# A change to a kernel

A Trainium2 kernel in Tile. Each change is traced through the code before it is run; then its result is given, and at the end why.

## The inputs

From the reference program:

~~~python
D_MODEL = 1024
BATCH = 1
SEQ = 1024
DEPTH = 2
F32 = jnp.float32
GDN_HEADS = 6
GDN_DK = 64
GDN_DV = 64
GDN_CONV = 5
GDN_CHUNK = 64
GDN_QK_W = GDN_HEADS * GDN_DK
GDN_W = GDN_HEADS * GDN_DV
GDN_QKV_W = 2 * GDN_QK_W + GDN_W
MLA_HEADS = 6
MLA_NOPE = 64
MLA_ROPE = 32
MLA_V = 64
MLA_Q_RANK = 192
MLA_KV_RANK = 128
MLA_QBLOCK = 128
ROPE_THETA = 10000.0
MLA_W = MLA_HEADS * MLA_V
RWKV_HEADS = 4
RWKV_HD = 64
RWKV_DECAY_LORA = 64
RWKV_ICLR_LORA = 64
RWKV_W = RWKV_HEADS * RWKV_HD
RWKV_SHIFT_W = 3 * RWKV_W + RWKV_DECAY_LORA + RWKV_ICLR_LORA
RWKV_LN_EPS = 64e-5
D_MIX = GDN_W + MLA_W + RWKV_W
NORM_EPS = 1e-6
N_IN = sum(width for _, width in IN_LAYOUT)
DEPTH_2 = 1
N_META = 16
D_CONV = D_MODEL
CONV_WIDTH = 31
HG_HEADS = 8
HG_DK = 128
HG_DV = D_MODEL // HG_HEADS
D_HK = HG_HEADS * HG_DK
D_HV = HG_HEADS * HG_DV
CHUNK = 64
EPS = 1e-6
SPLIT_SIZES = (D_CONV, D_CONV, D_CONV, D_HK, D_HK, D_HV, D_HV, D_MODEL, D_MODEL)
_first_inputs = second_inputs
def setup_inputs(seed=0):
    out = dict(first_inputs(seed))
    for name, value in second_inputs(seed + 1).items():
        if name != "x":
            out[name + "_2"] = value
    return out
def setup_inputs(seed=0):
    import zlib
    import numpy as np
    out = dict(_drawn_inputs(seed))
    spreads = {}
    factors = {'gdn_norm_g': 3.007,
     'mla_q_norm_g': 8.0,
     'mla_kv_norm_g': 8.0,
     'rwkv_k_k': 3.812,
     'rwkv_k_a': 3.398,
     'rwkv_ln_g': 4.195,
     'rwkv_ln_b': 3.82}
    for name, (base, spread) in spreads.items():
        noise = np.random.default_rng([zlib.crc32(name.encode()), seed]).standard_normal(out[name].shape)
        drawn = base * np.exp(spread * noise) if base else spread * noise
        out[name] = jnp.asarray(drawn.astype(out[name].dtype))
    for name, factor in factors.items():
        out[name] = (out[name] * factor).astype(out[name].dtype)
    return out
~~~

## The kernel

This version passes the check below. Parts that the changes do not touch are left out, as marked.

~~~python
# ... lines 1 to 3 stand in the diff
import concourse.bacc as bacc
import concourse.bass as bass
import concourse.tile as tile
from concourse import mybir
from concourse._compat import with_exitstack
from concourse.bass_utils import run_bass_kernel_spmd
F32 = mybir.dt.float32
F32R = mybir.dt.float32r
I32 = mybir.dt.int32
AF = mybir.ActivationFunctionType
ALU = mybir.AluOpType
AX = mybir.AxisListType
# ... lines 16 to 22 stand in the diff
HALVES = [slice(0, 512), slice(512, 1024)]
def constants():
    cols, at = [], {}
    def put(name, a):
        a = np.asarray(a, np.float32)
        if a.shape[0] < 128:
            a = np.concatenate([a, np.zeros((128 - a.shape[0], a.shape[1]), np.float32)])
        at[name] = (sum(c.shape[1] for c in cols), a.shape[1])
        cols.append(a)
    i64 = np.arange(64)
    le = (i64[:, None] <= i64[None, :]).astype(np.float32)
    gt = (i64[:, None] > i64[None, :]).astype(np.float32)
    z = np.zeros((64, 64), np.float32)
    put("ident", np.eye(128))
    put("eye2", np.concatenate([np.eye(64)] * 2))
    put("bones", np.kron(np.eye(2), np.ones((64, 64))))
    put("ones", np.ones((128, 128)))
    put("eps6s", np.full((128, 128), 1e-6))
    put("trif", np.block([[le, z], [z, le.T]]))
    put("mseg", np.block([[gt, z], [z, gt.T]]))
    put("tri", np.concatenate([le, le.T]))
    lt = gt.T
    part = np.zeros((128, 2))
    part[64:76, 0] = 1
    part[76:88, 1] = 1
    put("rowsel", part)
    put("eps6", np.full((128, 1), 1e-6))
    put("lnq", np.full((128, 1), math.log(0.125)))
    put("zero", np.zeros((128, 1)))
    put("one", np.ones((128, 1)))
    put("eps12", np.full((128, 1), 1e-12))
    put("epsr", np.full((128, 1), 64e-5))
    inv = (np.float32(10000.0) ** (-np.arange(16, dtype=np.float32) / np.float32(16))).astype(np.float32)
    fr = np.zeros((128, 2), np.float32)
    fr[64:80, 0] = fr[80:96, 0] = inv
    fr[64:80, 1], fr[80:96, 1] = -1, 1
    put("freq", fr)
    put("rwf", np.block([[le, lt], [le, lt]]))
    put("rwb", np.block([[le.T, gt], [le.T, gt]]))
    s_, t_ = np.arange(32)[:, None], np.arange(32)[None, :]
    fm = [np.eye(32)]
    for lv in (1, 2, 4, 8, 16):
        fm.append(((s_ // (2 * lv)) == (t_ // (2 * lv))) & ((s_ // lv) % 2 == 0) & ((t_ // lv) % 2 == 1))
    put("fine", np.tile(np.concatenate([m.astype(np.float32) for m in fm], 1), (4, 1)))
    return np.ascontiguousarray(np.concatenate(cols, 1)), at
CONST, CAT = constants()
def reset_mask(k, pool, n, first, step, dt=mybir.dt.bfloat16, tag="rm"):
    m = pool.tile([128, n], dt, tag=tag, name=k.name("rm"))
    k.nc.gpsimd.memset(m, 1.0)
    k.nc.gpsimd.memset(m[:, 0:1], 0.0)
    k.nc.gpsimd.memset(m[:, first::step], 0.0)
    return m
class K:
    def __init__(self, tc, ctx):
        self.tc, self.nc, self.ctx = tc, tc.nc, ctx
        self.n, self.csts = 0, {}
    def pool(self, name, bufs=1, **kw):
        return self.ctx.enter_context(self.tc.tile_pool(name=name, bufs=bufs, **kw))
    def c(self, name):
        a, n = CAT[name]
        t, first = self.csts["rw" if name in ("rwf", "rwb") else name if name == "fine" else ""]
        return t[:, a - first : a - first + n]
    def constants(self, pool, part, first, last):
        a, b = CAT[first][0], sum(CAT[last])
        t = pool.tile([128, b - a], F32, name=self.name("cst"))
        self.nc.sync.dma_start(t, self.cst_d[:, a:b])
        self.csts[part] = (t, a)
    def psum(self, ex, **banks):
        return [
            ex.enter_context(self.tc.tile_pool(name=self.name(nm), bufs=b, space=PSUM, reuse_waits="tile"))
            for nm, b in banks.items()
        ]
    def name(self, s):
        self.n += 1
        return f"{s}_{self.n}"
def b3(ap, n):
    return ap.unsqueeze(2).broadcast_to([ap.shape[0], ap.shape[1], n])
def rsqrt_to(k, out, src, bias_eps, bias_ln="zero", scale=1.0):
    nc = k.nc
    nc.scalar.activation(out, src, AF.Ln, bias=k.c(bias_eps), scale=scale)
    nc.scalar.activation(out, out, AF.Exp, bias=k.c(bias_ln), scale=-0.5)
def gdn_prep(k, misc, prm, eg_dram):
# ... lines 105 to 126 left out
    ps = k.ps.tile([128, 512], F32, tag="mm", name=k.name("ps"))
# ... lines 128 to 144 left out
    for i, m in enumerate(("trif", "mseg", "bones")):
# ... lines 146 to 158 left out
def gdn_front(k, hp, raw, prm, decays, eg_dram):
# ... lines 160 to 175 left out
        for sl in HALVES:
# ... lines 177 to 182 left out
    yield
# ... lines 184 to 193 left out
    def transposed(x, name):
        out = halves_of(g, n(name))
        for b in range(2):
# ... lines 197 to 201 left out
            for d, h in enumerate(dh):
# ... lines 203 to 218 left out
        ps = k.ps.tile([128, 512], F32, tag="mm", name=n("ps"))
        nc.tensor.matmul(ps, lhsT=k.c("mseg"), rhs=gt.rearrange("p n i -> p (n i)"), start=True, stop=True)
# ... lines 221 to 223 left out
    yield
    am = g.tile([128, 32, CH], F32, tag="b8", name=n("am"))
    for b in range(2):
# ... lines 227 to 230 left out
        for z in range(2):
            ps = k.ps.tile([128, 2, 4, CH], F32, tag="mm", name=n("ps"))
            for w, x in enumerate((kv, qv)):
# ... lines 234 to 237 left out
            for w in range(2):
                for a in range(2):
                    for d, (pv, av) in enumerate(blocks):
# ... lines 241 to 243 left out
    yield
# ... lines 245 to 259 left out
    yield
# ... lines 261 to 274 left out
        ps = k.ps.tile([128, 512], F32, tag="mm", name=n("ps"))
# ... lines 276 to 282 left out
        ps = k.ps.tile([128, 512], F32, tag="mm", name=n("ps"))
# ... lines 284 to 310 left out
    yield dict(u=vt, wt=gk, kd=kd, pt=pt, qg=q2, ge=ge)
def gdn_scan(k, hp, F, prm, y_out):
# ... lines 313 to 318 left out
        ps = k.pso.tile([128, 512], F32, tag="o", name=n("pso"))
# ... lines 320 to 331 left out
    for s in range(NST):
        after = (s + 1) % NST
# ... lines 334 to 353 left out
        if s in (9, 11):
            y.append(g.tile([128, 512], F32, tag="fx", name=n("y")))
# ... lines 356 to 360 left out
    for x in y:
        sq = g.tile([128, T + 4] if tag == "pad" else [128, 512], F32, tag=tag, name=n("sq"))[:, :512]
        nc.scalar.activation(sq, x, AF.Square)
        ps = k.pss.tile([128, 512], F32, tag="sc", name=n("ps"))
        nc.tensor.matmul(ps, lhsT=k.c("bones"), rhs=sq, start=True, stop=True)
        nc.scalar.activation(sq, ps, AF.Ln, bias=k.c("eps6"), scale=1.0 / 64)
        sqs.append(sq)
    for sl, x, sq in zip(HALVES, y, sqs):
# ... lines 369 to 415 left out
    for sl in HALVES:
# ... lines 417 to 421 left out
    for ps, sl in zip(pss, HALVES):
        nc.tensor.matmul(ps, lhsT=k.c("bones"), rhs=sq[:, sl], start=True, stop=True)
    for ps, sl in zip(pss, HALVES):
# ... lines 425 to 438 left out
def rwkv_early(k, gi, d, F, prm, P, w2a2, E):
# ... lines 440 to 453 left out
    for sl in HALVES:
        pss = [k.rx.tile([128, 512], F32, tag="mm", name=n("ps")) for _ in range(2)]
        for ps, h in zip(pss, (slice(0, 64), slice(64, 128))):
# ... lines 457 to 459 left out
        yield
# ... lines 461 to 471 left out
    for sl in HALVES:
# ... lines 473 to 489 left out
        for sl in HALVES:
# ... lines 491 to 499 left out
    for b in range(4):
        pss = [k.rx.tile([128, 512], F32, tag="mm", name=n("ps")) for _ in range(2)]
        for j in range(4):
            c = b * 4 + j
            for z, ps in enumerate(pss):
                h = slice(z * 64, z * 64 + 64)
                nc.tensor.matmul(ps[:, j * 128 : j * 128 + 128], lhsT=kbf[h, c], rhs=rkf[h, c], start=True, stop=True)
        for z, ps in enumerate(pss):
# ... lines 508 to 511 left out
            yield
# ... lines 513 to 520 left out
def rwkv_late(k, d, v_, E):
# ... lines 522 to 531 left out
    for b in range(4):
        ps = psum()
# ... lines 534 to 541 left out
        yield
    for b in range(4):
        cs = slice(b * 4, b * 4 + 4)
        ps = psum()
# ... lines 546 to 548 left out
        ps = psum()
# ... lines 550 to 552 left out
        yield
# ... lines 554 to 565 left out
    for b in range(2):
        ns = slice(b * 16, b * 16 + 16)
        ps = psum()
# ... lines 569 to 574 left out
        ps = psum()
# ... lines 576 to 581 left out
        yield
    for b in range(2):
        bs = slice(b * 8, b * 8 + 8)
        for z in range(2):
# ... lines 586 to 599 left out
            yield
        for what in range(3):
# ... lines 602 to 614 left out
            yield
def rwkv_scan(k, d, E, ys):
# ... lines 617 to 620 left out
    for s in range(1, NST - 1):
        ps = k.rx.tile([128, 512], F32, tag="mm", name=n("psg"))
# ... lines 623 to 625 left out
        yield
    for b in range(2):
        ps = k.rx.tile([128, 512], F32, tag="mm", name=n("psy"))
        last = 6 if d == 1 and b == 1 else 7
        for own in (True, False):
            for j in range(8):
                c = b * 8 + j
                s = c if d == 0 else 15 - c
                for i, z in enumerate(zr):
# ... lines 635 to 637 left out
                    elif s:
# ... lines 639 to 644 left out
        yield
# ... lines 646 to 656 left out
    for ps, sl in zip(pss, HALVES):
        nc.tensor.matmul(ps, lhsT=k.c("bones"), rhs=ys[:, sl], start=True, stop=True)
    sq = g.tile([128, T + 2], F32, tag="t4", name=n("sq"))[:, :T]
    for ps, sl in zip(pss, HALVES):
# ... lines 661 to 663 left out
    for sl in HALVES:
# ... lines 665 to 702 left out
def mla(k, pool, raw, prm, wuq, wukv, cs_d, y_out):
# ... lines 704 to 716 left out
    for sl in HALVES:
# ... lines 718 to 720 left out
    for sl in HALVES:
# ... lines 722 to 725 left out
        ps = k.mS.tile([128, 512], F32, tag="S", name=n("ps"))
        yield nc.tensor.matmul(ps, lhsT=k.c("ones"), rhs=s0, start=True, stop=False)
        yield nc.tensor.matmul(ps, lhsT=k.c("ones")[lo], rhs=s1[lo], start=False, stop=True)
# ... lines 729 to 733 left out
        ps = k.mS.tile([128, 512], F32, tag="S", name=n("ps"))
        yield nc.tensor.matmul(ps, lhsT=k.c("ones"), rhs=s0, start=True, stop=True)
        rsqrt_to(k, s0, ps, "eps6", scale=1.0 / 128)
        nc.vector.scalar_tensor_tensor(ckv[:, sl], ckv[:, sl], prm("kvng"), s0, op0=ALU.mult, op1=ALU.mult)
    for hp in range(3):
# ... lines 739 to 746 left out
        for b in range(2):
            ps = k.mT.tile([128, 512], F32, tag="T", name=n("ps"))
            for j in range(4):
                t = b * 4 + j
                yield nc.tensor.matmul(ps[:, j * 128 : j * 128 + 128], lhsT=ckv[:, t * 128 : t * 128 + 128], rhs=wv, start=True, stop=True)
# ... lines 752 to 757 left out
        def values(z, tp, p):
# ... lines 759 to 762 left out
            for b in range(4):
                ps = k.mT.tile([128, 512], F32, tag="T", name=n("ps"))
                for j in range(2):
                    kt = b * 2 + j
                    for i in range(2):
                        c = j * 256 + i * 128
                        yield nc.tensor.transpose(ps[:, c : c + 128], p[i][kt // 4][:, (kt % 4) * 128 : (kt % 4) * 128 + 128], k.c("ident"))
# ... lines 770 to 772 left out
                for j in range(2):
# ... lines 774 to 776 left out
                    for i, (o, l, r) in enumerate(two[::-1] if kt == 7 else two):
                        yield nc.tensor.matmul(o, lhsT=l, rhs=r[:, c], start=kt + i == 0, stop=kt + i == 8)
# ... lines 779 to 782 left out
        def queries(z, hf):
            sl = HALVES[hf]
            ps = k.mS.tile([128, 512], F32, tag="S", name=n("ps"))
            yield nc.tensor.matmul(ps[0:96], lhsT=wa[:, z * 96 : z * 96 + 96], rhs=cq0[:, sl], start=True, stop=False)
            yield nc.tensor.matmul(ps[0:96], lhsT=wb[:, z * 96 : z * 96 + 96], rhs=mc[lo, sl], start=False, stop=True)
# ... lines 788 to 790 left out
        before = ()
        yield from queries(0, 0)
        for z in range(2):
            for sl in HALVES:
                ps = k.mS.tile([128, 512], F32, tag="S", name=n("ps"))
                yield nc.tensor.matmul(ps[lo], lhsT=wk[:, z * 128 : z * 128 + 64], rhs=ckv[:, sl], start=True, stop=True)
                nc.scalar.activation(kh[lo, sl], ps[lo], AF.Copy)
                nc.vector.tensor_tensor(kl[lo, sl], ps[lo], kh[lo, sl].bitcast(F32), op=ALU.subtract)
            sums = g.tile([128, 8, 2], F32, tag="sums", name=n("sums"))
            for hf, sl in enumerate(HALVES):
                for tp in range(2):
                    if tp == 1 and z + hf < 2:
                        yield from queries(z + hf, 1 - hf)
                    pp = []
                    for i in range(2):
                        t = hf * 4 + tp * 2 + i
                        ts = slice(t * 128, t * 128 + 128)
                        pss = [k.mS.tile([128, 512], F32, tag="S", name=n("pss")) for _ in range(2)]
                        m = g.tile([128, 3], F32, tag="m", name=n("m"))
                        for h, ks in enumerate(HALVES):
                            for c, (qx, kx) in enumerate(((qh, kh), (qh, kl), (ql, kh))):
                                yield nc.tensor.matmul(pss[h], lhsT=qx[:, ts], rhs=kx[:, ks], start=c == 0, stop=c == 2)
                            nc.vector.reduce_max(m[:, h : h + 1], pss[h], axis=AX.X)
                        nc.vector.tensor_scalar(m[:, 2:3], m[:, 0:1], m[:, 1:2], -SCALE, op0=ALU.max, op1=ALU.mult)
                        p = [g.tile([128, 512], F32, tag="p", name=n("p")) for _ in range(2)]
                        for h in range(2):
                            nc.scalar.activation(p[h], pss[h], AF.Exp, bias=m[:, 2:3], scale=SCALE, accum_out=sums[:, t, h : h + 1])
                        pp.append(p)
                    yield from before
                    before = values(z, hf * 2 + tp, pp)
            nc.vector.tensor_tensor(rs[:, :, z], sums[:, :, 0], sums[:, :, 1], op=ALU.add)
        yield from before
        nc.vector.reciprocal(rs, rs)
        for b, sl in enumerate(HALVES):
            rr = g.tile([128, 4, 2, 64], F32, tag="p", name=n("rr"))
            nc.gpsimd.tensor_copy(rr, rs[:, b * 4 : b * 4 + 4].unsqueeze(3).broadcast_to([128, 4, 2, 64]))
            ps = k.mT.tile([128, 512], F32, tag="T", name=n("ps"))
            for j in range(4):
                yield nc.tensor.transpose(ps[:, j * 128 : j * 128 + 128], rr[:, j].rearrange("p h e -> p (h e)"), k.c("ident"))
            nc.vector.tensor_tensor(y[:, sl], y[:, sl], ps, op=ALU.mult)
        nc.sync.dma_start(y_out[hp], y)
def split_hi_lo(k, hi, lo, src, hi_eng="act", lo_eng="pool"):
    nc = k.nc
    if hi_eng == "act":
        first = nc.scalar.activation(hi, src, AF.Copy)
    else:
        first = getattr(nc, hi_eng).tensor_copy(hi, src)
    e = nc.gpsimd if lo_eng == "pool" else nc.vector
    e.tensor_tensor(lo, src, hi.bitcast(F32), op=ALU.subtract)
    return first
class Weight:
    def __init__(self, k, wsrc):
        self.k, self.src, self.parts, self.at = k, wsrc, [], {}
    def load(self, c):
        self.raw = self.k.wp.tile([128, 4, 128], F32, tag="wr", name=self.k.name("wr"))
        self.k.nc.sync.dma_start(self.raw, self.src[:, c * 4 : c * 4 + 4])
    def split(self, after=None):
        k = self.k
        p = [k.wp.tile([128, 4, 128], F32R, tag=t, name=k.name(t)) for t in ("wh", "wl")]
        first = split_hi_lo(k, *p, self.raw)
        if after is not None:
            k.tc.add_manual_dep(first.ins, after.ins.name, SYNC, reason="after the load")
        self.parts.append(p)
    def __call__(self, a):
        return lambda i: self.parts[i // 4][a][:, i % 4]
SYNC = mybir.DependencyInfo(mybir.DependencyClass.Sync, mybir.DependencyReason.DATA)
def product(k, ps, w, x, sl):
    nc = k.nc
    for i in range(8):
        for a, b in ((0, 0), (0, 1), (1, 0)):
            yield nc.tensor.matmul(ps, lhsT=w(a)(i), rhs=x[b](i)[:, sl], start=i == 0 and a == b, stop=i == 7 and a == 1)
def dense_steps(k, jobs, pieces=HALVES, wait=False):
    jobs = iter(jobs)
    def take():
        j = next(jobs, None)
        return j and (j, Weight(k, j[0]))
    cur = take()
    for c in range(2):
        cur[1].load(c)
        cur[1].split()
    while cur:
        (_, x, evac), w = cur
        nxt = take()
        if nxt:
            nxt[1].load(0)
        j, m = 0, 24 * len(pieces)
        for hf, sl in enumerate(pieces):
            ps = k.psd.tile([128, 512], F32, tag="d", name=k.name("psd"))[:, : sl.stop - sl.start]
            for ins in product(k, ps, w, x, sl):
                yield ins
                j += 1
                if nxt and j == 12:
                    nxt[1].split(ins if wait else None)
                    nxt[1].load(1)
                elif nxt and j == m - 10:
                    nxt[1].split(ins if wait else None)
            evac(hf, sl, ps)
        cur = nxt
def run(steps):
    for _ in steps:
# ... lines 891 to 914 stand in the diff
        self.acc = pool.tile([128, T], F32, tag=tag, name=k.name("acc"))
        self.seen = set()
    def add(self, x, sl, g=None):
        nc, a = self.k.nc, self.acc[:, sl]
        first = (sl.start, sl.stop) not in self.seen
        self.seen.add((sl.start, sl.stop))
        if self.sq_tag:
            sq = a
            if not first:
                sq = self.pool.tile([128, 512], F32, tag=self.sq_tag, name=self.k.name("sq"))[:, : sl.stop - sl.start]
            nc.scalar.activation(sq, x, AF.Square, scale=1.0 if g is None else g)
            x = sq
        elif first:
            self.eng.tensor_copy(a, x)
        if not first:
            self.eng.tensor_tensor(a, a, x, op=ALU.add)
    def rows(self, ps, sl, start=True, stop=True, by="ones"):
        self.k.nc.tensor.matmul(ps, lhsT=self.k.c(by), rhs=self.acc[:, sl], start=start, stop=stop)
class Stream:
    def __init__(self, k, g=None):
        self.k, self.g, self.ctx = k, g, ExitStack()
        pool = self.ctx.enter_context(k.tc.tile_pool(name=k.name("xs"), bufs=1, side="right", reuse_waits="tile"))
        self.pool = Tagged(pool, dict(x=8, a1=1, a2=1, sq=2, r=2, nt=4))
        self.x = []
        self.s1 = Sums(k, self.pool, "a1", "sq", k.nc.gpsimd if g is not None else None)
        self.s2 = None if g is None else Sums(k, self.pool, "a2", "sq")
    def tile(self):
        t = self.pool.tile([128, T], F32, tag="x", name=self.k.name("x"))
        self.x.append(t)
        return t
    def done(self, i, sl):
        x = self.x[i][:, sl]
        if self.s2:
            self.s2.add(x, sl, self.g[:, i : i + 1])
        self.s1.add(x, sl)
    def split_norm(self, gcols, dst):
        k, nc = self.k, self.k.nc
        rs = []
        for sl in HALVES:
            ps = k.ps.tile([128, 512], F32, tag="mm", name=k.name("ps"))
            if self.s2:
                self.s2.rows(ps, sl, stop=False)
                self.s1.rows(ps, sl, start=False, by="eps6s")
            else:
                self.s1.rows(ps, sl)
            r = self.pool.tile([128, 512], F32, tag="r", name=k.name("r"))
            nc.scalar.activation(r, ps, AF.Ln, bias=k.c("eps12" if self.s2 else "eps6"), scale=1.0 / 1024)
            rs.append(r)
        for r in rs:
            nc.scalar.activation(r, r, AF.Exp, scale=-0.5)
        for r, sl in zip(rs, HALVES):
            for i in range(8):
                t = self.pool.tile([128, 512], F32, tag="nt", name=k.name("nt"))
                nc.vector.scalar_tensor_tensor(t, self.x[i][:, sl], gcols[:, i : i + 1], r, op0=ALU.mult, op1=ALU.mult)
                split_hi_lo(k, *dst(i, sl), t, lo_eng="pool" if i % 2 else "dve")
    def norm(self, gcols, out):
        k, nc = self.k, self.k.nc
        rs = []
        for sl in HALVES:
            ps = k.ps.tile([128, 512], F32, tag="mm", name=k.name("ps"))
            self.s1.rows(ps, sl)
            r = self.pool.tile([128, 512], F32, tag="r", name=k.name("r"))
            nc.scalar.activation(r, ps, AF.Ln, bias=k.c("eps6"), scale=1.0 / 1024)
            rs.append(r)
        for r in rs:
            nc.scalar.activation(r, r, AF.Exp, scale=-0.5)
        for r, sl in zip(rs, HALVES):
            for i in range(8):
                x = self.x[i][:, sl]
                nc.vector.scalar_tensor_tensor(x, x, gcols[:, i : i + 1], r, op0=ALU.mult, op1=ALU.mult)
                out(i, sl)
    def close(self):
        self.ctx.close()
NM = 16
T2 = T + NM
P3 = [slice(0, 352), slice(352, 696), slice(696, 1040)]
P2 = [slice(16, 528), slice(528, 1040)]
NCK = 8
def conv31(eng, out, pad, w, bias):
    eng.tensor_scalar(out, pad[:, 0:T], w[:, 0:1], bias, op0=ALU.mult, op1=ALU.add)
    for j in range(1, 31):
        eng.scalar_tensor_tensor(out, pad[:, j : j + T], w[:, j : j + 1], out, op0=ALU.mult, op1=ALU.add)
def hgrn_head(k, h, w4, hh, hl, prm, lbp, out_d):
# ... lines 998 to 1032 left out
        ps = k.ps.tile([128, 512], F32, tag="mm", name=n("ps"))
# ... lines 1034 to 1043 left out
    for li, lv in enumerate((0, 1, 2, 4, 8, 16, 32, 64)):
# ... lines 1045 to 1076 left out
        elif lv == 32:
# ... lines 1078 to 1096 left out
    S = g.tile([128, 128], F32, tag="S", name=n("S"))
    nc.scalar.activation(S, pk[:, 0:128], AF.Copy)
    for bk in range(2):
        po = k.pso.tile([128, 512], F32, tag="o", name=n("po"))
        for j in range(4):
# ... lines 1102 to 1104 left out
            nc.tensor.matmul(oc, lhsT=S, rhs=qe[:, c * 128 : c * 128 + 128], start=False, stop=True)
            if c < NCK - 1:
                pk = k.ps.tile([128, 512], F32, tag="mm", name=n("pk"))
                nc.tensor.matmul(pk[:, 0:128], lhsT=kt[:, c], rhs=vt[:, c], start=True, stop=True)
                S2 = g.tile([128, 128], F32, tag="S", name=n("S"))
                nc.vector.scalar_tensor_tensor(S2, S, el[:, c : c + 1], pk[:, 0:128], op0=ALU.mult, op1=ALU.add)
                S = S2
        sl = slice(bk * 512, bk * 512 + 512)
# ... lines 1113 to 1115 left out
        ps = k.ps.tile([128, 512], F32, tag="mm", name=n("ps"))
        nc.tensor.matmul(ps, lhsT=k.c("ones"), rhs=sq, start=True, stop=True)
# ... lines 1118 to 1121 left out
def second(k, xs, prm_d, prm_at, fng, meta, w_in, w_conv, w_rec, w_out, cw, out):
    tc, nc = k.tc, k.nc
    n = k.name
    with ExitStack() as lx:
# ... lines 1126 to 1150 left out
        with ExitStack() as hx:
# ... lines 1152 to 1173 left out
            with tc.tile_pool(name=n("w2"), bufs=1, reuse_waits="tile") as wpool, \
                    tc.tile_pool(name=n("hg"), bufs=1, reuse_waits="tile") as g:
                k.wp = Tagged(wpool, dict(wr=1, wh=3, wl=3, st=2))
                k.g = Tagged(g, dict(ug=2, pad=2, cw=2, ls=1, q=1, sg=1, f=1, vi=1, b=1, kk=1, vt=1, kt=1, qe=1, el=1, acc=1, d=2, o=1, S=2, sq=1))
                k.attn = []
                for i in range(2):
                    t = g.tile([128, NCK, 128], F32, name=n("attn"))
                    nc.gpsimd.memset(t, 0.0)
                    k.attn.append(t)
                cs, pads = {}, {}
                def spill(i, dst):
                    def evac(j, sl, ps):
                        st = k.wp.tile([128, 512], F32, tag="st", name=n("st"))
                        nc.scalar.activation(st, ps, AF.Sigmoid)
                        nc.sync.dma_start(dst[:, j * 512 : j * 512 + 512], st)
                    dense(k, w_in[i], hh, hl, evac, P2)
# ... lines 1190 to 1228 left out
                def gate_z(i):
                    nc.scalar.activation(cs[i], cs[i], AF.Silu, bias=pf("lnb")[:, i : i + 1])
                    def evac(j, sl, ps):
                        st = k.wp.tile([128, 512], F32, tag="st", name=n("st"))
                        nc.scalar.activation(st, ps, AF.Silu)
                        c = cs[i][:, j * 512 : j * 512 + 512]
                        nc.gpsimd.tensor_tensor(c, c, st, op=ALU.mult)
                    dense(k, w_in[16 + i], hh, hl, evac, P2)
# ... lines 1237 to 1251 left out
        with tc.tile_pool(name=n("fin"), bufs=1, reuse_waits="tile") as g, ExitStack() as px:
# ... lines 1253 to 1256 left out
            def split_all(get):
                his, los = [], []
                for i in range(8):
# ... lines 1260 to 1264 left out
                    his.append(hi)
                    los.append(lo)
# ... lines 1267 to 1273 left out
            def job1(i):
                t = cp.tile([128, T], F32, tag="c", name=n("mg"))
                z = load(sm[i])
                mg.append(t)
                return w_conv[i], hl1, lambda j, sl, ps: nc.vector.tensor_tensor(t[:, sl], ps, z[:, sl], op=ALU.mult)
            run(dense_steps(k, map(job1, range(8))))
            hl2 = split_all(lambda i: load(rd[i]))
            def job2(i):
                z = load(sr[i])
                def evac(j, sl, ps):
                    nc.vector.tensor_tensor(z[:, sl], ps, z[:, sl], op=ALU.mult)
                    nc.gpsimd.tensor_tensor(mg[i][:, sl], mg[i][:, sl], z[:, sl], op=ALU.add)
                return w_rec[i], hl2, evac
            run(dense_steps(k, map(job2, range(8))))
            hl3 = split_all(lambda i: mg[i])
            def job3(i):
                x = xs.tile()
                nc.sync.dma_start(x, xr[i])
                def evac(j, sl, ps):
                    nc.vector.tensor_tensor(x[:, sl], x[:, sl], ps, op=ALU.add)
                    xs.done(i, sl)
                return w_out[i], hl3, evac
            run(dense_steps(k, map(job3, range(8))))
            xs.norm(pf("fg"), lambda i, sl: nc.sync.dma_start(out[i][:, sl], xs.x[i][:, sl]))
            xs.close()
def lay_prm2(inp):
    q = lambda x: inp[x + "_2"]
    out, at = [], {}
    for nm, v in (("ng", q("norm_g")[0]), ("cb", q("conv_b")[0]), ("lng", q("ln_g")[0]), ("lnb", q("ln_b")[0]),
# ... lines 1303 to 1305 left out
        out.append(v.reshape(8, 128).T)
# ... lines 1307 to 1317 left out
def lay_prm1(inp, L):
    q = lambda x: inp[x][L]
    out, at = [], {}
    def put(nm, a):
        a = np.asarray(a, np.float32)
        if a.shape[0] < 128:
            a = np.concatenate([a, np.zeros((128 - a.shape[0], a.shape[1]), np.float32)])
        at[nm] = (sum(c.shape[1] for c in out), a.shape[1])
        out.append(a)
    def rows(v, base):
        a = np.zeros((128, 1), np.float32)
        a[base : base + v.size, 0] = v.reshape(-1)
        return a
    put("ng", q("norm_g").reshape(8, 128).T)
    cw = q("gdn_conv")
    put("cw", np.concatenate([cw[:, a * 384 + hp * 128 : a * 384 + hp * 128 + 128].T for hp in range(3) for a in range(3)], 1))
    put("dtb", rows(q("gdn_dt_bias"), 64))
    put("alog", rows(q("gdn_a_log"), 64))
    put("gng", np.tile(q("gdn_norm_g"), 2)[:, None])
    put("qng", np.stack([q("mla_q_norm_g")[:128], np.concatenate([q("mla_q_norm_g")[128:], np.zeros(64, np.float32)])], 1))
    put("kvng", q("mla_kv_norm_g")[:, None])
    def tiles7(m):
        return np.stack([m[768:896]] + [m[a * 256 + g * 128 : a * 256 + g * 128 + 128] for g in range(2) for a in range(3)], 1)
    put("mu0", tiles7(q("rwkv_mu")[0]))
    put("mu1", tiles7(q("rwkv_mu")[1]))
    put("w0", q("rwkv_w0").reshape(4, 128).T)
    put("a0", q("rwkv_a0").reshape(4, 128).T)
    for x in ("k_k", "k_a", "r_k", "ln_g", "ln_b"):
        put(x, q("rwkv_" + x).reshape(2, 128).T)
    w2 = np.concatenate([q("rwkv_w2").transpose(1, 0, 2), q("rwkv_a2").transpose(1, 0, 2)], 0).reshape(128, 512)
    put("w2a2", w2)
    return np.ascontiguousarray(np.concatenate(out, 1)), at
def cols1():
    off, at = 0, {}
    for nm, w in (("gate", 1024), ("q", 384), ("k", 384), ("v", 384), ("a", 12), ("b", 12), ("cq", 192), ("ckv", 128),
                  ("kr", 32), ("r", 256), ("rk", 256), ("rv", 256), ("wd", 64), ("ad", 64)):
        at[nm] = off
        off += w
    r = lambda nm, a, n: list(range(at[nm] + a, at[nm] + a + n))
    c = r("cq", 128, 64) + r("a", 0, 12) + r("b", 0, 12) + [-1] * 8 + r("kr", 0, 32)
    for hp in range(3):
        for nm in "qkv":
            c += r(nm, hp * 128, 128)
    c += r("wd", 0, 64) + r("ad", 0, 64)
    for g in range(2):
        for nm in ("r", "rk", "rv"):
            c += r(nm, g * 128, 128)
    c += r("cq", 0, 128) + r("ckv", 0, 128)
    c += r("gate", 0, 1024)
    return np.array(c)
TI = dict(misc=0, gdn=1, wdad=10, rw=11, cq0=17, ckv=18, gate=19)
def lay_w(w, cols=None):
    if cols is not None:
        z = np.concatenate([w, np.zeros((w.shape[0], 1), w.dtype)], 1)
        w = z[:, cols]
    n = w.shape[1] // 128
    return np.ascontiguousarray(w.reshape(8, 128, n, 128).transpose(2, 1, 0, 3))
def layer(k, L, xs, x_in, x_out, prm_d, prm_at, w_in, w_out, wuq, wukv, cs, next_g):
    tc, nc = k.tc, k.nc
    n = k.name
    with ExitStack() as lx:
        pool = lambda nm, **kw: lx.enter_context(tc.tile_pool(name=n(nm), bufs=1, reuse_waits="tile", **kw))
        lp = pool("lp")
        k.small = lp
        npr = prm_at["w2a2"][0]
        prm = lp.tile([128, npr], F32, tag="prm", name=n("prm"))
        nc.sync.dma_start(prm, prm_d[:, :npr])
        pf = lambda nm: prm[:, prm_at[nm][0] : prm_at[nm][0] + prm_at[nm][1]]
        dp = pool("dp", space=DRAM)
        proj = [dp.tile([128, T], F32, name=n("proj")) for _ in range(NT1)]
        ys = [dp.tile([128, T], F32, name=n("yd")) for _ in range(8)]
        eg = dp.tile([12, T], F32, name=n("eg"))
        with ExitStack() as hx:
            k.pss, k.pso, k.ps, k.psd = k.psum(hx, pss=1, pso=1, ps=3, psd=2)
            hp_ = hx.enter_context(tc.tile_pool(name=n("h"), bufs=1, reuse_waits="tile"))
            hh = hp_.tile([128, 8, T], F32R, name=n("hh"))
            hl = hp_.tile([128, 8, T], F32R, name=n("hl"))
            xs.split_norm(pf("ng"), lambda i, sl: (hh[:, i, sl], hl[:, i, sl]))
            xs.close()
            with ExitStack() as gx:
                wpool = gx.enter_context(tc.tile_pool(name=n("w"), bufs=1, reuse_waits="tile"))
                k.wp = Tagged(wpool, dict(wr=1, wh=3, wl=3, st=1))
                def job(i):
                    def evac(hf, sl, ps):
                        st = k.wp.tile([128, 512], F32, tag="st", name=n("st"))[:, : sl.stop - sl.start]
                        nc.scalar.activation(st, ps, AF.Silu if i >= TI["gate"] else AF.Copy)
# ... lines 1404 to 1410 stand in the diff
                    fronts = [gdn_front(k, hp, [proj[1 + 3 * hp + a] for a in range(3)], pf, decays, eg) for hp in range(3)]
                    next(fronts[0])
                    misc = k.g.tile([128, T], F32, tag="b4", name=n("misc"))
                    nc.sync.dma_start(misc, proj[0])
                    decays.extend(gdn_prep(k, misc, pf, eg))
# ... lines 1416 to 1425 stand in the diff
            k.g = Tagged(rp, RWKV_BUFS, {x: r2 for x in ("ga", "gb", "vz", "lan", "xl", "lt")})
            k.rm = reset_mask(k, rp, T, 0, CH)
            k.constants(rp, "rw", "rwf", "rwb")
            P = rwkv_prep(k, proj[TI["wdad"]], pf)
            w2a2 = rp.tile([128, 2, 256], F32, name=n("w2a2"))
            nc.sync.dma_start(w2a2.rearrange("p d c -> p (d c)"), prm_d[:, npr:])
            steps = mla(k, mp, [proj[0], proj[TI["cq0"]], proj[TI["ckv"]]], pf, wuq, wukv, cs, ys[3:6])
            Fs, Es, yts = {}, {}, {}
            def part(x):
                w, u = x[0], int(x[1])
                gi, d = u // 2, u % 2
                if w == "F":
                    Fs[u] = rwkv_features(k, u, [proj[TI["rw"] + 3 * u + a] for a in range(3)], pf, P)
                elif w == "V":
                    Fs[u]["v"] = load_shifted(k, proj[TI["rw"] + 3 * u + 2], pf, 3 + 3 * u, P["c0"], "f4")
                elif w == "E":
                    Es[u] = {}
                    yield from rwkv_early(k, gi, d, Fs[gi], pf, P, w2a2, Es[u])
                elif w == "L":
                    yield from rwkv_late(k, d, Fs[gi]["v"], Es[u])
                elif w == "S":
                    if d == 0:
                        yts[gi] = k.g.tile([128, T], F32, tag="f4", name=n("ys"))
                    yield from rwkv_scan(k, d, Es[u], yts[gi])
                elif w == "O":
                    rwkv_finish(k, u, Fs[u], pf, P, yts[u], ys[6 + u])
            for x in SEQ_B.split():
                weave([(int(p[2:] or 1), part(p)) for p in x.split("+")], steps)
            run(steps)
        xs = Stream(k, next_g)
        with tc.tile_pool(name=n("o"), bufs=1, reuse_waits="tile") as g, ExitStack() as px:
            (k.psd,) = k.psum(px, psd=4)
            k.wp = Tagged(g, dict(wr=2, wh=4, wl=4, y=2, sg=2, mh=8, ml=8))
            mh, ml = [], []
            for i in range(8):
                y, sg = (k.wp.tile([128, T], F32, tag=t, name=n(t)) for t in ("y", "sg"))
                nc.sync.dma_start(y, ys[i])
                nc.sync.dma_start(sg, proj[TI["gate"] + i])
                nc.vector.tensor_tensor(y, y, sg, op=ALU.mult)
                h, l = (k.wp.tile([128, T], F32R, tag=t, name=n(t)) for t in ("mh", "ml"))
                for sl in HALVES:
                    split_hi_lo(k, h[:, sl], l[:, sl], y[:, sl], lo_eng="pool" if i % 2 else "dve")
                mh.append(h)
                ml.append(l)
            def job(i):
                x = xs.tile()
                nc.sync.dma_start(x, x_in[i])
                def evac(hf, sl, ps):
                    nc.vector.tensor_tensor(x[:, sl], x[:, sl], ps, op=ALU.add)
                    xs.done(i, sl)
                    if hf == 1 and x_out:
                        nc.sync.dma_start(x_out[i], x)
                return w_out[i], ((lambda j: mh[j]), (lambda j: ml[j])), evac
            run(dense_steps(k, map(job, range(8))))
        return xs
@with_exitstack
def hybrid_kernel(ctx, tc, A, at1, at2, out):
    nc = tc.nc
    k = K(tc, ctx)
    cp = k.pool("cp")
    k.cst_d = A["cst"]
    k.constants(cp, "", "ident", "freq")
    o = at2["fng"][0]
    fng = cp.tile([128, 8], F32, name="fng")
    nc.sync.dma_start(fng, A["prm_2"][:, o : o + 8])
    dp = k.pool("dpx", space=DRAM)
    x = [A["xT"][i] for i in range(8)]
    cs = dp.tile([64, T], F32, name="cs")
    with tc.tile_pool(name="rows0", bufs=1, reuse_waits="tile") as rows:
        k.rows = rows
        ct = rows.tile([128, T], F32, name="ct")
        rope_tables(k, A["pos"], ct)
        nc.sync.dma_start(cs, ct[64:128])
    xs = Stream(k)
    for i in range(8):
        t = xs.tile()
        for sl in HALVES:
            nc.sync.dma_start(t[:, sl], x[i][:, sl])
            xs.done(i, sl)
    for L in range(2):
# ... lines 1506 to 1544 left out
~~~

## The check

Each version is built for the chip and then run in the instruction-level simulator with its race detector on. The run must end, and the outputs must be finite and agree with the reference within bounds. A version can fail by a data race, a semaphore race, a deadlock, NaN or inf, wrong values, a read of memory that it has not written, or a refusal by the build. The simulator fills memory that was never written with NaN and refuses most reads of bytes that still belong to an earlier tile. Tile gives a tile its slot at its first write; tiles of one tag take their slots in the order in which the code first writes them, while other ready work may be reordered; a deadlock over slots is found when the kernel is built. The race detector takes semaphore waits and drains, with what follows from them, as order. Queue order serves between TensorE's matmuls and transposes, except in the row-tile case below; on another engine it does not order a compute instruction's write after an earlier compute instruction's read, whatever the distance. It also counts as data races, when nothing orders them, two engines on one PSUM bank and 32-partition quadrant, reads included; two matmuls from different row tiles of one tiling mode into one bank and quadrant; and two Pool instructions in which different Q7 cores both read or both write the same 16 partitions, the cores being counted from each operand's start partition. A wait on an engine's compute instruction covers its earlier compute instructions. Most reads of SBUF or PSUM bytes last written under another tensor's name are refused, padding included.

## Change 1, to the kernel above

~~~diff
--- before.py
+++ after.py
@@ -1,3 +1,4 @@
+import itertools
 import math
 from contextlib import ExitStack
 import numpy as np
@@ -16,7 +17,7 @@
 PSUM = bass.MemoryType.PSUM
 DRAM = bass.MemoryType.DRAM
 T = 1024
-SEQ_A = "0 0 1 1 1 0 1 S0 2 2 2 1 2 S1 2 S2"
+SEQ_A = "0 0 T3 1 1 1 0 1 S0 T3 2 2 2 1 2 S1 2 S2"
 SEQ_B = "F0 V0 E0 E1 F1 L0 S0+L12 V1 S1+E22 E3 L2 S2+L32 O0 S3 O1"
 NST = 16
 CH = 64
@@ -891,24 +892,6 @@
         pass
 def dense(k, wsrc, xh, xl, evac, pieces=HALVES):
     run(dense_steps(k, [(wsrc, ((lambda i: xh[:, i]), (lambda i: xl[:, i])), evac)], pieces))
-def paced(k, steps):
-    nc = k.nc
-    ticks = []
-    left = 0
-    for j, ins in enumerate(steps):
-        if j < 4 * 48:
-            yield ins
-            continue
-        if left == 0:
-            left = 1 if j < 20 * 48 else 2
-            window = 4 - left
-            if len(ticks) >= window:
-                k.tc.add_manual_dep(ins.ins, ticks[-window].ins.name, SYNC, reason="pace")
-        yield ins
-        left -= 1
-        if left == 0:
-            ticks.append(nc.sync.nop())
-            k.tc.add_manual_dep(ticks[-1].ins, ins.ins.name, SYNC, reason="pace")
 class Sums:
     def __init__(self, k, pool, tag, sq_tag=None, eng=None):
         self.k, self.pool, self.sq_tag, self.eng = k, pool, sq_tag, eng or k.nc.vector
@@ -1404,7 +1387,8 @@
                         nc.sync.dma_start(proj[i][:, sl], st)
                     return w_in[i], ((lambda j: hh[:, j]), (lambda j: hl[:, j])), evac
                 steps = dense_steps(k, map(job, ORDER), wait=True)
-                run(paced(k, steps))
+                tiles = lambda n: run(itertools.islice(steps, n * 48))
+                tiles(4)
                 with tc.tile_pool(name=n("g"), bufs=1, reuse_waits="tile") as g:
                     k.g = Tagged(g, GDN_BUFS)
                     decays = []
@@ -1416,10 +1400,13 @@
                     next(fronts[0])
                     F = [None] * 3
                     for x in SEQ_A.split():
-                        if x[0] == "S":
+                        if x[0] == "T":
+                            tiles(int(x[1:]))
+                        elif x[0] == "S":
                             gdn_scan(k, int(x[1]), F[int(x[1])], pf, ys[int(x[1])])
                         else:
                             F[int(x)] = next(fronts[int(x)])
+                    run(steps)
         with ExitStack() as px:
             k.mT, k.mS, k.rx, k.mo = k.psum(px, mT=2, mS=2, rx=3, mo=1)
             rp, r2, mp = (px.enter_context(tc.tile_pool(name=n(x), bufs=1, reuse_waits="tile")) for x in ("r", "s", "m"))
~~~

### Trace

1. The hunks in order.
 - `import itertools` is added, with no device effect.
 - `SEQ_A` gains two `T3` items, a new kind of schedule entry.
 - `paced` is removed, along with its `nc.sync.nop()` ticks and its `add_manual_dep` edges.
 - `run(paced(k, steps))` becomes `tiles(4)`, where `tiles` runs `itertools.islice(steps, n * 48)`. It touches the matmuls into tag "d" (pool `psd`, 2 banks), weights "wr", "wh", "wl", staging "st", and the DRAM tiles `proj[i]`.
 - The `SEQ_A` loop gains a "T" branch, and `run(steps)` goes after the loop, inside the `g` pool.

2. The removed block first. `paced` placed dependencies only from matmuls to `nc.sync.nop()` ticks and from ticks to later matmuls, with reason "pace". No data passed through them. The semaphores for "st", "d" and `proj` come from Tile's tracking of accesses, so no data wait leaves with the block. `nxt[1].split(ins if wait else None)` keeps its own edge. Closed: pacing is not a data order.

3. The name `n` inside `tiles = lambda n: run(itertools.islice(steps, n * 48))` is a parameter, so it shadows the layer's `n = k.name` only within the lambda. Later `n("g")` still means `k.name`. Parsing: `x[0] == "T"` gives `int("3")` = 3. Closed.

4. Counts of front stages. The yields of `gdn_front` are four bare ones and `yield dict(...)`, five in all. Front 0 gets two `next` calls before the loop and three "0" items, which makes five. Fronts 1 and 2 get five items each. `S0`, `S1` and `S2` each follow the fifth stage of their front. Closed by the count.

5. Does 48 match one output tile? In `dense_steps`, `product` yields 8 × 3 = 24 matmuls per piece, and `HALVES` has two pieces, so `m` = 48. The loads and splits at `j == 12` and `j == m - 10` = 38 fall inside the tile. The count agrees, but the position at which the generator stops has to be traced.

6. The stop position. The loop body is
 `for ins in product(k, ps, w, x, sl):` / `yield ins` / `j += 1` ... and then `evac(hf, sl, ps)`.
 The evacuation runs only when the generator is resumed after the 24th yield of a piece. `islice` with stop 192 hands out 192 items and ends without resuming the generator a further time.
 - First trip, `tiles(4)`: items 1 to 24 are tile one, half 0. Resuming for item 25 runs `evac(0, ...)`. Resuming for item 49 runs `evac(1, ...)` of tile one. Items 169 to 192 are tile four, half 1, and the generator rests at the 192nd yield. Seven half-evacuations have been issued for the first four tiles. The eighth, `evac(1, slice(512, 1024), ps)` of the fourth tile, has not.
 - That missing call holds the only write, `nc.sync.dma_start(proj[i][:, sl], st)`, of columns 512 to 1023 of that tile.

7. Is the missing half read before the generator resumes? After `tiles(4)` come `next(fronts[0])`, `nc.sync.dma_start(misc, proj[0])`, `gdn_prep`, another `next(fronts[0])`, and items "0 0". Only then does `T3` resume `steps`.
 `ORDER` is not printed, so which index is fourth is not shown. If it is 0, the printed load of `misc` reads all 1024 columns with half of them unwritten. If it is 1 to 3, front 0 reads it through `raw`; those reads stand in left-out lines, so the exact stage is not shown. The question needs a form that does not depend on `ORDER`.

8. That form is the whole loop. By the end of `SEQ_A` the consumed tiles are 4 + 3 + 3 = 10, so 480 items. By the same count, the generator rests at item 480 with half 1 of the tenth tile not evacuated.
 The reads made by then are `proj[0]` for `misc` and `proj[1 + 3 * hp + a]` for hp 0 to 2 and a 0 to 2, which are indices 1 to 9. That is ten distinct tiles. All three fronts have finished their five stages, and `yield dict(u=vt, wt=gk, ..., qg=q2, ...)` names results of v, k and q over the sequence. `run(steps)`, which would issue the missing `evac`, comes after the loop.
 Ten full tiles are needed, and at most nine and a half have been written in trace order. With the natural order 0 to 9, the late half is `proj[9][:, 512:1024]`, the v of head pair 2. With any other order, either the late half belongs to one of the ten or some needed tile is missing entirely.

9. Could Tile's scheduling put the write first? Dependencies are recorded from the trace. A read traced before a write gives the later write a write-after-read edge, so the write is held behind the read. Reordering of ready work cannot turn it into a producer. The suspicion stands: the front's load of that half has no writer.

10. What do those bytes hold? `proj` tiles come from pool `dp` in DRAM, one name each. Half 0 was written. Half 1 has never been written in layer 0, so the simulator's fill of NaN stands there. The load is a read of unwritten memory. No wait cycle arises from it: the late DMA waits for the load, and the load does not wait for the late DMA.

11. Remaining places. PSUM: `psd` has 2 banks and `k.ps`, `k.pss`, `k.pso` are separate pools, 3 + 1 + 1 + 2 = 7 banks, within the 8 that the Trainium skill gives per partition. The pending "d" tile stays live while a front or a scan runs, but the fronts use "mm" and the scans "o" and "sc", so no slot cycle closes here. SBUF is unchanged: the `g` pool was already nested inside the `w` pool. At the tail, `run(steps)` drains the rest before `gx` closes, so `proj` from index 10 on is complete before `rwkv_prep` and `mla`.

12. Weighing. The decisive fault is the half tile whose `evac` sits behind the last yield of each `islice`. It is met at the first boundary, possibly already at the load of `misc` or the first stage of front 0, and by the ten-tile count it must be met by the end of front 2 on every schedule. It should first show as a read of DRAM bytes that nothing has written. NaN is the nearest alternative label. A deadlock or race has no printed support.

Verdict before the run: it reads memory that it has not written, or goes out of bounds (chance of passing: 4 in 100).

### Result

The version produced NaN or inf.

~~~text
NonfiniteError: proj_36_181 has 65536 nan elements, 50%
~~~

## Trying a fix

Step 6 found it: each `islice` stops before the last half's `evac`. The 65536 NaN elements, 50% of `proj_36_181`, are that tile's unwritten 128 × 512 half. The repair must reach every last `evac`; one matmul taken ahead shifts the rests from 192, 336, 480 to 193, 337, 481.

~~~diff
--- before.py
+++ after.py
@@ -1389,4 +1389,5 @@
                 steps = dense_steps(k, map(job, ORDER), wait=True)
                 tiles = lambda n: run(itertools.islice(steps, n * 48))
+                next(steps)
                 tiles(4)
                 with tc.tile_pool(name=n("g"), bufs=1, reuse_waits="tile") as g:
~~~

Resuming for item 193, 337 or 481 first issues the previous tile's last `evac`, so four, seven and ten whole tiles precede their fronts. The new rest leaves one started "d" tile beside the evacuated one, within `psd`'s two banks. The count passed to `tiles` stays whole. The remaining risks are the unprinted `ORDER`, which likely puts the needed tiles first, and a hidden fault from interleaving without `paced`; both look small. Chance of passing: 88 in 100.

The patched version passed the check.

The pass confirms the cause: with one item taken ahead, every rest of the generator lies past the last `evac` of its slice. The patch cures the fault and gives up no part of the change; the first matmul of the next tile only moves before each pause. The forecast leans on the unprinted `ORDER`, a guess at left-out lines; the pass does not show its order. The patched version was not run on a chip.

## Why change 1 failed

The deciding rule is Python's: a generator runs nothing after a yield until it is resumed. Tile takes dependencies from trace order, so a DMA into `proj` that is traced after the load can only follow that load, never feed it.

Before the change, `run(paced(k, steps))` exhausted the generator before the `g` pool opened, with the same `evac` line in place. A chip would load stale DRAM, so it would be harmed.

The trace in hindsight. The forecast of a failure and its mechanism was right, but its label was not: the verdict named a read of unwritten memory, and the check reported NaN, which step 12 held only as the nearest alternative. Steps 6 and 8 decided the case and hold: the first found where the slice ends, the second made the fault independent of `ORDER`. The false expectation is in step 12, that the check would label the read of the unwritten bytes a read of unwritten memory; it labelled it NaN. Steps 7 and 8 rested on left-out lines for the fronts' loads, and step 7 named only conditional cases for `ORDER`. The result shows one half unwritten, but not which boundary met it first. The trace named no second fault, and the patched version passed without showing one.

To carry over. When a generator that emits kernel instructions is newly driven in slices rather than to exhaustion, check what code lies between its last yield of a slice and the next resume, and whether anything traced in between reads what that code writes.
